# A change to a kernel

A Trainium2 kernel in raw Bass. Each change is traced through the code before it is run; then its result is given, and at the end why.

## The inputs

From the reference program:

~~~python
D_MODEL = 1024
BATCH = 1
SEQ = 512
DEPTH = 2
CTX_LEN = 256
GRID_W = 64
HEAD_DIM = 64
A_HEADS = 8
A_KV_HEADS = 2
A_WINDOW = 128
A_BLOCK = 128
B_HEADS = 8
NA_ROWS = 8
NA_COLS = 16
C_CH = 512
C_KSIZE = 31
M_HEADS = 4
M_DIM = 128
M_CHUNK = 128
N_BRANCH = 4
BRANCH_W = 512
N_EXPERTS = 16
EXPERT_FF = 1024
CAPACITY_FACTOR = 2
ROPE_BASE = 10000.0
LN_EPS = 1e-6
NEG_INF = -1e30
PROJ_SIZES = (A_HEADS * HEAD_DIM, A_KV_HEADS * HEAD_DIM, A_KV_HEADS * HEAD_DIM,
              B_HEADS * HEAD_DIM, B_HEADS * HEAD_DIM, B_HEADS * HEAD_DIM,
              2 * C_CH,
              M_HEADS * M_DIM, M_HEADS * M_DIM, M_HEADS * M_DIM, M_HEADS * M_DIM, 4 * M_HEADS)
PROJ_W = sum(PROJ_SIZES)
kernel_name = 'hybrid_dit_parallel_mixers_ec_moe'
_drawn_inputs = setup_inputs
def setup_inputs(seed: int = 0) -> dict:
    key = jax.random.key(seed)
    ks = jax.random.split(key, 40)
    f32 = jnp.float32
    D = D_MODEL
    beta = (8.0 * DEPTH) ** -0.25
    nrm = lambda k, shape, s: jax.random.normal(k, shape, f32) * s
    f_bias = jnp.linspace(3.0, 6.0, M_HEADS, dtype=f32)[None, :]
    mlstm_gate_b = jnp.concatenate([nrm(ks[10], (DEPTH, M_HEADS), 0.1), f_bias + nrm(ks[11], (DEPTH, M_HEADS), 0.1),
                                    nrm(ks[12], (DEPTH, M_HEADS), 0.1), f_bias + nrm(ks[13], (DEPTH, M_HEADS), 0.1)], axis=-1)
    return {
        'x': nrm(ks[0], (BATCH, SEQ, D), 1.0),
        'c': nrm(ks[1], (BATCH, D), 1.0),
        'ctx': nrm(ks[2], (BATCH, CTX_LEN, D), 1.0),
        'c_ctx': nrm(ks[3], (D,), 1.0),
        'w_mod': nrm(ks[4], (DEPTH, D, 6 * D), 0.5 * D ** -0.5),
        'b_mod': nrm(ks[5], (DEPTH, 6 * D), 0.02),
        'w_in': nrm(ks[6], (DEPTH, D, PROJ_W), D ** -0.5),
        'attn_sink': nrm(ks[7], (DEPTH, A_HEADS), 0.5),
        'na_rpb': nrm(ks[8], (DEPTH, B_HEADS, 2 * NA_ROWS - 1, 2 * NA_COLS - 1), 0.1),
        'conv_w': nrm(ks[9], (DEPTH, C_KSIZE, C_CH), C_KSIZE ** -0.5),
        'conv_b': nrm(ks[14], (DEPTH, C_CH), 0.02),
        'conv_ln_g': 1.0 + nrm(ks[15], (DEPTH, C_CH), 0.02),
        'conv_ln_b': nrm(ks[16], (DEPTH, C_CH), 0.02),
        'mlstm_gate_b': mlstm_gate_b,
        'w_branch': nrm(ks[17], (DEPTH, N_BRANCH, BRANCH_W, D), beta * BRANCH_W ** -0.5),
        'w_gate': nrm(ks[18], (DEPTH, D, N_BRANCH * D), D ** -0.5),
        'b_gate': nrm(ks[19], (DEPTH, N_BRANCH * D), 0.02),
        'w_out': nrm(ks[20], (DEPTH, D, D), beta * D ** -0.5),
        'ln1_g': 1.0 + nrm(ks[21], (DEPTH, D), 0.02),
        'ln1_b': nrm(ks[22], (DEPTH, D), 0.02),
        'w_router': nrm(ks[23], (DEPTH, D, N_EXPERTS), D ** -0.5),
        'w_exp_gate': nrm(ks[24], (DEPTH, N_EXPERTS, D, EXPERT_FF), D ** -0.5),
        'w_exp_up': nrm(ks[25], (DEPTH, N_EXPERTS, D, EXPERT_FF), D ** -0.5),
        'w_exp_down': nrm(ks[26], (DEPTH, N_EXPERTS, EXPERT_FF, D), beta * EXPERT_FF ** -0.5),
        'ln2_g': 1.0 + nrm(ks[27], (DEPTH, D), 0.02),
        'ln2_b': nrm(ks[28], (DEPTH, D), 0.02),
    }
def setup_inputs(seed=0):
    import zlib
    import numpy as np
    out = dict(_drawn_inputs(seed))
    spreads = {}
    factors = {'attn_sink': 64.0,
     'na_rpb': 64.0,
     'conv_b': 8.0,
     'conv_ln_g': 24.61,
     'conv_ln_b': 24.16,
     'b_gate': 8.0}
    for name, (base, spread) in spreads.items():
        noise = np.random.default_rng([zlib.crc32(name.encode()), seed]).standard_normal(out[name].shape)
        drawn = base * np.exp(spread * noise) if base else spread * noise
        out[name] = __import__('jax').numpy.asarray(drawn.astype(out[name].dtype))
    for name, factor in factors.items():
        out[name] = (out[name] * factor).astype(out[name].dtype)
    return out
~~~

## The kernel

This version passes the check below. Parts that the changes do not touch are left out, as marked.

~~~python
import concourse.bass as bass
from concourse import mybir
from contextlib import ExitStack, contextmanager
import numpy as np
P = 128
D = 1024
KD = D // P
DEPTH = 2
LAT, CTX = 512, 256
TOK = LAT + CTX
TL, TC = LAT // P, CTX // P
NT = TL + TC
# ... lines 13 to 16 left out
MU = 2 * MH
KS = 31
HALO = KS // 2
BW = 512
FB = BW // P
NBR = 4
E = 16
CAPL, CAPC = 2 * LAT // E, 2 * CTX // E
CAP = CAPL + CAPC
# ... lines 26 to 30 left out
RING = 4
TLAG, OLAG = 2, 3
NPROB, NSOFT, NTURN = 3, 5, 3
WB = 2048
QC = WB // KD
NCH = 512
# ... lines 37 to 39 left out
MV = P + 1
MOD_BLOCKS = 6 * D // QC
MOD_FIRST = 8
IN_BLOCKS = 22
EXP_BLOCKS = 12
MIX_SPLITS = IN_BLOCKS + 2 * 2 * NBR
# ... lines 46 to 53 stand in the diff
S_CONV, S_AB, S_D, S_O, S_MERGE = 0, 4, 14, 20, 22
ROPE_AT = (12, 15, 17, 19, 25, 28)
def expert_block(b):
# ... lines 57 to 61 left out
    before = sum(g < b for g in G_SPLITS)
# ... lines 63 to 69 left out
def ring_plan(l):
    def pair(g, i):
        return [("mod", layer, 2 * p + b) for layer, p in MOD_GROUPS[g][i:i + 1] for b in range(2)] if l == 0 else []
    plan = [("mod", 0, b) for b in range(MOD_FIRST)] + pair(0, 0) + pair(0, 1) if l == 0 else []
    for q in range(IN_BLOCKS):
        if q in MOD_AB:
            plan += pair(*MOD_AB[q])
        if q in MOD_D:
            plan += pair(*MOD_D[q])
# ... lines 79 to 90 stand in the diff
B_EXP = [FIRST[l] + len(PLAN[l]) for l in range(DEPTH)]
ORD = [{key: FIRST[l] + i for i, key in enumerate(PLAN[l])} for l in range(DEPTH)]
def split_block(l, q):
# ... lines 94 to 96 left out
a_max rows1_in router_in slots slots_out rows2_in acc_zero put_zero e_put e_val pair_in xg x2 x_out mod_cols modb_in mod_moved mod_stored modt_in mod_turned h_tmp h_hi h_done xhat_T
conv_glu rope_done rope_rot conv_sum conv_sq conv_sumsq a_exp a_scores a_probT a_turned a_out a_values m_cum
m_u m_uT m_cm m_cmT m_nM m_args m_rows m_scores m_arg m_keys m_weights m_wrow m_qh m_num m_mm m_kw m_state m_outer o_sig o_mm o_gated o_out
o_turned z_part p_y xn xn_hi xn_lo h2_tmp xn_T r_logits r_aff r_affT r_slotT g_out g_mm e_acc e_hid e_turned e_hH e_hL
# ... lines 101 to 103 left out
""".split()
# ... lines 105 to 111 left out
def outs_before(l, i):
    return sum(outs for _, _, _, outs in half_steps(l)[:i])
# ... lines 114 to 127 left out
class Chain:
    def __init__(self, eng, sem):
        self.eng, self.sem, self.n, self.at = eng, sem, 0, None
# ... lines 131 to 133 left out
    def wait(self, lag=0):
        self.eng.wait_ge(self.sem, self.n - lag if self.at is None else self.at + self.n - lag)
# ... lines 136 to 138 left out
        self.sem, self.before, self.now = sem, 0, 0
# ... lines 140 to 142 left out
    def at(self, v):
        return self.sem, v + self.before
    def next_layer(self):
        self.before, self.now = self.before + self.now, 0
# ... lines 147 to 152 left out
class Parts:
# ... lines 154 to 160 left out
    def by(self, b, j):
        return (self.ring_used, 1) if self.place[b, j] is None else self.early.by(1)
    def of(self, b, j):
        n = self.place[b, j]
        return (self.ring_used, b + 1) if n is None else self.early.at(n)
def build(nc, A, out):
# ... lines 167 to 171 left out
    with ctx:
# ... lines 173 to 178 left out
        def S(name, l=None):
            assert (name in LAYER_SIGNALS) == (l is not None), name
            return sems[name]
        mod_d = nc.dram_tensor("mod_d", (DEPTH, 2, 6 * D), f32, kind="Internal").ap()
        x_d = nc.dram_tensor("x_d", (NT, P, D), f32, kind="Internal").ap()
# ... lines 184 to 189 left out
        hx = ctx.enter_context(nc.sbuf_tensor("hx", [P, 2 * KD * TOK], f32r))
        area = sb("area", [P, AREA])
        consts = sb("consts", [P, 4 * P + 3 * P])
        s2T = sb("s2T", [P, KD, 2])
# ... lines 194 to 199 left out
        ps = ctx.enter_context(nc.psum_tensor("ps", [P, 8, 512], f32))
# ... lines 201 to 205 left out
        def cut(t, at, *shape):
            n = int(np.prod(shape))
            assert at + n <= t.shape[1], (at, n, t.shape)
            v = t[:, at:at + n]
            if len(shape) == 2:
                v = v.rearrange("p (a b) -> p a b", a=shape[0])
            if len(shape) == 3:
                v = v.rearrange("p (a b c) -> p a b c", a=shape[0], b=shape[1])
            return v, at + n
# ... lines 215 to 217 left out
        ys, work = area[:, 0:NBR * FB * TOK], area[:, NBR * FB * TOK:AREA]
        WORK = AREA - NBR * FB * TOK
        h_hi, h_lo, _ = parts_of(hx, 0, KD, TOK)
        xn_hi, xn_lo, _ = parts_of(hx, 0, NT, D)
        y_v = [cut(ys, i * FB * TOK, FB, TOK)[0] for i in range(NBR)]
        mod_row, o = cut(work, 0, MOD_FIRST * QC)
# ... lines 224 to 232 stand in the diff
                if runs and runs[-1][0] == layer:
                    runs[-1][3] += 1
                else:
# ... lines 236 to 238 left out
        xhat, _ = cut(ys, o, NT, D)
        htmp, _ = cut(work, 0, 2, KD, P)
# ... lines 241 to 244 left out
        vB, _ = cut(ys, 2 * FB * TOK, NT, BW)
# ... lines 246 to 259 left out
        hD, _ = cut(ys, 0, NT, BW)
# ... lines 261 to 266 left out
        lf_c, _ = cut(mcols, o2, NT, MU)
# ... lines 268 to 277 left out
        m_row, _ = cut(work, oD, 3, P)
        sig_o, _ = cut(work, oG, 2, QC)
        zT, _ = cut(work, WORK - KD * TOK, KD, TOK)
# ... lines 281 to 287 left out
        h2t, _ = cut(work, 0, 2, KD, P)
        wr, _ = cut(work, 2 * D, KD, E)
# ... lines 290 to 299 left out
        xgT, _ = cut(ys, 0, KD, E, CAP)
        acc, o = cut(work, 0, NT, D)
        pair, o = cut(work, o, 2, TOK)
# ... lines 303 to 315 left out
        rows2, _ = cut(ys, NT * D, 4, D)
# ... lines 317 to 347 left out
        class Split:
# ... lines 349 to 353 left out
            def mixers_to(self, l, end):
                key = "split" + self.which
                for q in range(state.get((key, l), 0), min(end, MIX_SPLITS)):
                    n = split_block(l, q)
                    if self.which == "hi":
                        self.eng.wait_ge(ring_in[n % RING], 16 * (n // RING + 1))
                        if q >= 2:
                            self.eng.wait_ge(ring_used, split_block(l, q - 2) + 1)
                        nc.scalar.activation(part[:, q % 2, 0, :], raw[:, n % RING, :], ACT.Copy).then_inc(S("split_h"), 1)
                    else:
                        self.eng.wait_ge(S("split_h"), l * (MIX_SPLITS + EXP_BLOCKS * E) + q + 1)
                        self.tt.tensor_tensor(part[:, q % 2, 1, :], raw[:, n % RING, :],
                                              part[:, q % 2, 0, :].bitcast(f32), ALU.subtract).then_inc(S("split_p"), 1)
                    state[key, l] = q + 1
# ... lines 368 to 376 left out
        def layer(l):
            @block.sync
            def _(sp):
# ... lines 380 to 391 left out
                def load(src, k, cols):
                    nonlocal n
                    slot_free(n)
                    dst = raw[:, n % RING, :]
                    if k:
                        dst = dst.rearrange("p (k n) -> p k n", k=k)
                        src = src[:, cols:cols + WB // k].rearrange("(k p) n -> p k n", p=P)
                    sp.dma_start(dst, src).then_inc(ring_in[n % RING], 16)
# ... lines 400 to 416 left out
                with sp.Fori(0, E // 2) as i:
                    for j in range(2 * EXP_BLOCKS):
# ... lines 419 to 424 left out
                        src = A[name][l, bass.ds(i * 2 + j // EXP_BLOCKS, 1), kh * NCH:(kh + 1) * NCH, c:c + NCH]
                        sp.dma_start(raw[:, (n0 + j) % RING, :].rearrange("p (k n) -> p k n", k=4),
                                     src.rearrange("a (k p) n -> p (a k) n", p=P)).then_inc(ring_in[(n0 + j) % RING], 16)
# ... lines 428 to 430 left out
            def _(pool):
                st = state.setdefault("pool", Stages(pool))
                load = nc.gpsimd.dma_start
                split = Split(pool, "lo")
# ... lines 435 to 438 left out
                for dst, name in ((consts[:, :], "consts"), (s2T[:, :, :], "cT"), (iotas[:, :], "iotas"))[:3 if l == 0 else 0]:
                    load(dst, A[name]).then_inc(S("const_in"), 16)
                full = tiles_out(l)
                def load_mod_bias(g):
                    if g:
                        pool.wait_ge(*S("mod_moved", 0).at(g))
                    for layer, p, i, n in mod_runs(g):
                        src = A["b_mod"][layer:layer + 1, 4 * P * p:4 * P * (p + n)].rearrange("o (q c n) -> c o q n", q=n, c=4)
                        for c in range(4):
                            load(mod_tiles(g)[32 * c:32 * c + 2, 1, i * P:(i + n) * P].rearrange("s (q n) -> s q n", q=n),
                                 src[c].to_broadcast([2, n, P])).then_inc(*S("modb_in", 0).by(16))
                def store_mod(g):
                    pool.wait_ge(*S("mod_moved", 0).at(g + 1))
                    for layer, p, i, n in mod_runs(g):
                        dst = mod_d[layer, :, 4 * P * p:4 * P * (p + n)].rearrange("s (q c n) -> c s q n", q=n, c=4)
                        for c in range(4):
                            load(dst[c], mod_tiles(g)[32 * c:32 * c + 2, 0, i * P:(i + n) * P].rearrange("s (q n) -> s q n", q=n)
                                 ).then_inc(*S("mod_stored", 0).by(16))
# ... lines 457 to 480 left out
                if l == 0:
                    load_mod_bias(0)
                nc.gpsimd.memset(cpad, 0.0).then_inc(*S("conv_zero", l).by(1))
                if l == 0:
                    store_mod(0)
                split.mixers_to(l, 1)
                st.leave()
                split.mixers_to(l, 2)
                if l == 0:
                    stored(0)
                    load_mod_bias(1)
# ... lines 492 to 494 left out
                if l == 0:
                    store_mod(1)
                    load_mod_bias(2)
                    store_mod(2)
                pool.wait_ge(*S("conv_tapped", l).at(1))
                load(yc_d[:, :, 0:full * P], yc[:, :, 0:full * P]).then_inc(*S("yc_out", l).by(16))
                split.mixers_from(l, S_D)
                split.mixers_to(l, S_D + 1)
# ... lines 503 to 505 left out
                def load_bias(i):
                    _, hh, n = head_pairs(l)[withbias[i]]
# ... lines 508 to 510 left out
                for i in range(len(withbias)):
                    if i == 2:
                        split.mixers_to(l, S_D + 2)
# ... lines 514 to 519 left out
                if l == 0:
                    load_mod_bias(3)
                split.mixers_to(l, S_O)
                if l == 0:
                    store_mod(3)
                split.mixers_to(l, S_O + 1)
# ... lines 526 to 529 left out
                split.mixers_to(l, S_O + 2)
# ... lines 531 to 535 left out
                                                ALU.mult).then_inc(*S("m_qh", l).by(1))
                st.leave()
                if l == 0:
                    load_modt(0, 2, 4)
# ... lines 540 to 545 stand in the diff
                                         A["ln1_g"][l:l + 1, :], A["ln1_b"][l:l + 1, :])):
                    load(rows1[:, v, :], src.to_broadcast([P, D])).then_inc(*S("rows1_in", l).by(16))
                load(wr, A["w_router"][l].rearrange("(k p) e -> p k e", p=P)).then_inc(*S("router_in", l).by(16))
                for t in range(full + 1):
                    if t < full:
# ... lines 551 to 554 left out
                        pool.wait_ge(*S("xn", l).at(t))
                        load(x1_d[t - 1], xt[:, (t - 1) % 2, :]).then_inc(*S("x1_out", l).by(16))
                pool.wait_ge(*S("x1_out", l).at(16 * full))
# ... lines 558 to 573 stand in the diff
                with turns(pool, E // 2) as i:
                    for j in range(2):
                        e = i * 2 + j
                        pool.wait_ge(ring_used, i * 2 * EXP_BLOCKS + (B_EXP[l] + EXP_BLOCKS * j - 4))
                        src = xgT[:, :, bass.ds(e, 1), :].rearrange("p k a c -> p k (a c)")
                        nc.gpsimd.tensor_copy(xg_hi, src).then_inc(*S("xg", l).by(1))
                        pool.drain()
                        nc.gpsimd.tensor_tensor(xg_lo, src, xg_hi.bitcast(f32), ALU.subtract
                                                ).then_inc(*S("xg", l).by(1))
                        pool.wait_ge(*S("e_put", l).at(i * 2 + j + 1))
                        for v in range(2):
                            load(pair[0:CAPL, v, 0:LAT], slot_d[l, v, bass.ds(e, 1), 0:LAT].to_broadcast([CAPL, LAT])
                                 ).then_inc(*S("pair_in", l).by(16))
                            if full == NT:
                                load(pair[CAPL:CAP, v, LAT:TOK],
# ... lines 589 to 596 left out
                for v, src in enumerate((mod_d[l, 0:1, 5 * D:6 * D], mod_d[l, 1:2, 5 * D:6 * D],
                                         A["ln2_g"][l:l + 1, :], A["ln2_b"][l:l + 1, :])):
                    load(rows2[:, v, :], src.to_broadcast([P, D])).then_inc(*S("rows2_in", l).by(16))
# ... lines 600 to 602 left out
                for t in range(full):
                    pool.wait_ge(*S("x2", l).at(t + 1))
                    dst = x_d[t] if l < DEPTH - 1 else out[0, t * P:(t + 1) * P, :]
                    load(dst, x2v[:, t, :]).then_inc(*S("x_out", l).by(16))
# ... lines 607 to 610 left out
            def _(pe):
                st = state.setdefault("pe", Stages(pe))
                mm = nc.tensor.matmul
# ... lines 614 to 629 left out
                def passes(dst, pairs):
                    for i, (a, b) in enumerate(pairs):
                        last = mm(dst, a, b, start=i == 0, stop=i == len(pairs) - 1)
                    return last
                def feature_major(bank, w, c, toks):
                    for a, b, bk in toks:
                        last = passes(ps[:, bank + bk, 0:b - a],
# ... lines 637 to 639 left out
                def token_major(dst, w, c0, c1, t):
                    return passes(dst, [(h[:, k, t * P:(t + 1) * P], w[u][:, k, c0:c1]) for k in range(KD)
                                        for h, u in ((h_hi, 0), (h_hi, 1), (h_lo, 0))])
                full = tiles_out(l)
                even = [(0, TOK // 2, 0), (TOK // 2, TOK, 1)]
# ... lines 645 to 651 stand in the diff
                            last = mm(ps[32 * c:32 * c + 2, MOD_BANKS[g], i * P:(i + 1) * P], s2T[:, k, :],
                                      ws[c // 2][:, k, c % 2 * P:(c % 2 + 1) * P], start=k == 0, stop=k == KD - 1)
                            if k == KD - 1 and c % 2:
                                last.then_inc(ring_used, 1)
                def turn_modt(rows):
                    pe.wait_ge(*S("modt_in", l).at(2 * rows))
                    nc.tensor.transpose(ps[:, 4, 0:rows], modt[0:rows, :], ident[0:rows, 0:rows]
                                        ).then_inc(*S("mod_turned", l).by(1))
                if l == 0:
                    for c in range(MOD_FIRST):
                        w = take()
                        passes(psf[0:2, c * QC:(c + 1) * QC], [(s2T[:, k, :], w[:, k, :]) for k in range(KD)]).then_inc(ring_used, 1)
# ... lines 664 to 673 left out
                for t in range(NT):
# ... lines 675 to 680 left out
                    if l == 0 and t < 2:
                        mod_pair(0, t)
# ... lines 683 to 693 left out
                def project(name, groups, done, depth, between={}, ahead={}):
                    pa = group_parts(name, l, groups)
                    block, w = None, None
                    for g, (b, j, _, kind, what, _) in enumerate(groups):
# ... lines 698 to 705 left out
                        bank = 2 * (g % depth)
                        if kind == "f":
                            last = feature_major(bank, w, j * P, some if what[0] == "q" else even)
                        else:
                            last = token_major(ps[:, bank, 0:P + 4 * MH] if what == "vA" else ps[:, bank, 0:QC],
                                               w, 0, P + 4 * MH if what == "vA" else QC, j)
                        last.then_inc(*pa.by(ORD[l]["in", b], j))
                def rope(j):
# ... lines 714 to 718 left out
                    src = y_v[0][:, j, 0:LAT] if j < FB else kA[:, j - FB, 0:LAT]
                    mm(ps[:, 6, :], rot, src, start=True, stop=True).then_inc(*S("rope_rot", l).by(1))
                project("ab_part", AB_GROUPS, S("ab_out", l), 3,
                        {0: lambda: pe.wait_ge(*S("conv_glu", l).at(3)), 2: lambda: pe.wait_ge(*S("conv_glu", l).at(4)),
                         **{ROPE_AT[j]: lambda j=j: rope(j) for j in range(6)}},
                        {} if l else {b: lambda at=at: mod_pair(*at) for b, at in MOD_AB.items()})
                st.leave()
                us, gs = head_pairs(l), turn_groups(l)
                def values(w):
                    u, b0, nb = gs[w]
                    kind, hh, t = us[u]
                    tiles = key_tiles(kind, t)
                    pe.wait_ge(*S("a_probT", l).at(w + 1))
                    if b0 == 0 and u >= 2:
                        pe.wait_ge(*S("a_out", l).at(u - 1))
                    for b in range(b0, b0 + nb):
                        for h2 in range(2):
                            c = hh // 2 * HD if kind == "A" else (2 * hh + h2) * HD
                            v = (vA if kind == "A" else vB)[:, tiles[b], c:c + HD]
                            last = mm(ps[h2 * HD:(h2 + 1) * HD, 6 + u % 2, 0:P], v,
                                      probT[:, w % NTURN, (2 * (b - b0) + h2) * P:(2 * (b - b0) + h2 + 1) * P],
                                      start=b == 0, stop=b == len(tiles) - 1)
                    last.then_inc(*S("a_values", l).by(1))
# ... lines 742 to 793 left out
                mm(ps[:, 1, 0:NT * MU], ones, lf_c[:, :, :], start=True, stop=True).then_inc(*S("m_cum", l).by(1))
# ... lines 795 to 800 left out
                mm(ps[:, 3, 2 * nr:3 * nr], ones[0:nr, :], m_row[0:nr, 2, 0:nr], start=True, stop=True).then_inc(*S("m_cmT", l).by(1))
# ... lines 802 to 804 left out
                def front(i):
                    j, d, ch, outs = hs[i]
                    c, io = slice(ch * P, (ch + 1) * P), outs_before(l, i)
                    if outs:
# ... lines 809 to 817 left out
                        for q in range(MH):
                            last = mm(ps[:, 2 + io % 2, q * P:(q + 1) * P], kD[:, q, c], y_v[3][:, q, c], start=True, stop=True)
# ... lines 820 to 827 left out
                for i, (j, d, ch, outs) in enumerate(hs):
                    if i + 1 < len(hs):
                        front(i + 1)
                    if outs:
# ... lines 832 to 838 left out
                        for q in range(MH):
                            dst = ps[:, 4 + q // 2, q % 2 * MV:(q % 2 + 1) * MV]
                            last = mm(dst, m_pt[:, io % 2, q, :], vD[:, ch, q, :], start=True, stop=j == 0)
                            if j:
                                last = mm(dst, m_qw[:, io % 2, q, :], cst[:, d * MH + q, :], start=False, stop=True)
                        last.then_inc(*S("m_mm", l).by(1))
                    if i < last_state:
# ... lines 846 to 848 left out
                        for q in range(MH):
                            last = mm(ps[:, 6 + q // 2, q % 2 * MV:(q % 2 + 1) * MV], m_kt[:, i % 2, q, :], vD[:, ch, q, :],
# ... lines 851 to 878 left out
                for it in range(2 * NBR):
                    i = BRANCHES[it % NBR]
                    if it == NBR - 1:
                        pe.wait_ge(*S("ya_in", l).at(16))
                    wb = None
                    for j in range(FB):
                        if j % 2 == 0:
                            wg = take_split()
                        if g >= 2:
                            pe.wait_ge(*S("z_part", l).at(g - 1))
                        feature_major(4 * (g % 2), wg, j % 2 * P, some).then_inc(*pa.by(*gate_part(l, it, j)))
                        if wb is None:
# ... lines 891 to 902 stand in the diff
                for t in range(full + 2):
                    if t < full:
                        if t >= 2:
# ... lines 906 to 918 left out
                    if t >= 2:
                        pe.wait_ge(*S("h2_tmp", l).at(t - 1))
                        if t == 2:
                            pe.wait_ge(*S("router_in", l).at(16))
                        passes(ps[:, 6, (t - 2) * E:(t - 1) * E], [(h2t[:, t % 2, k, :], wr[:, k, :]) for k in range(KD)]
# ... lines 924 to 940 stand in the diff
                last.then_inc(*S("r_slotT", l).by(1))
                st.leave()
                g = 0
# ... lines 944 to 969 left out
                with turns(pe, E // 2) as i:
                    for j in range(2):
                        pe.wait_ge(*S("xg", l).at(i * 4 + 2 * j + 2))
                        for b in range(EXP_BLOCKS):
# ... lines 974 to 980 left out
                            if b < 8:
                                bank, (x_hi, x_lo) = b // 2, (xg_hi, xg_lo)
                            else:
                                bank, (x_hi, x_lo) = 5 + b % 2, (hd_hi, hd_lo)
# ... lines 985 to 988 left out
                            for a, (x, y) in enumerate(pairs):
                                last = mm(ps[0:CAP, bank, :], x, y, start=kh == 0 and a == 0, stop=kh == 1 and a == len(pairs) - 1)
# ... lines 991 to 1007 left out
            def _(act):
# ... lines 1009 to 1011 left out
                split = Split(act, "hi")
                if l == 0:
                    act.wait_ge(S("const_in"), 48)
                    fn(s2T[:, :, :], s2T[:, :, :], ACT.Silu).then_inc(S("silu"), 1)
# ... lines 1016 to 1052 left out
                def copies(name, groups, done, depth, between={}):
                    pa = group_parts(name, l, groups)
                    for g, (b, j, count, _, what, idx) in enumerate(groups):
# ... lines 1056 to 1060 left out
                        bank = 2 * (g % depth)
# ... lines 1062 to 1071 left out
                        else:
                            dst = {"qA": y_v[0], "kA": kA, "qB": y_v[1], "kB": kB, "qD": y_v[3], "kD": kD}[what]
# ... lines 1074 to 1174 left out
                for it in range(2 * NBR):
                    for j in range(FB):
                        act.wait_ge(*pa.of(*gate_part(l, it, j)))
                        if g >= 2:
                            act.wait_ge(*S("z_part", l).at(g - 1))
                        col = it // NBR * FB + j
                        bank, bcol = 4 * (g % 2), mgate_b[:, BRANCHES[it % NBR], col:col + 1]
# ... lines 1182 to 1208 left out
                for k in range(KD):
                    for grp in range(3 if ctx_out else 2):
                        act.wait_ge(*S("g_mm", l).at(g + 1))
                        s = grp // 2
                        dst = xgT[:, k, 8 * grp:8 * grp + 8, 0:CAPL] if grp < 2 else xgT[:, k, :, CAPL:CAP]
# ... lines 1214 to 1221 left out
                def hi(i, s):
                    act.wait_ge(ring_in[(r0 + s) % RING], i * (16 * body // RING) + 16 * ((r0 + s) // RING + 1))
                    act.wait_ge(ring_used, i * body + (r0 + s - 2))
                    src = raw[:, (r0 + s) % RING, :].rearrange("p (k n) -> p k n", k=4)
                    fn(expert_part(s, 0), src, ACT.Copy).then_inc(S("split_h"), 1)
# ... lines 1227 to 1261 left out
            def _(dve):
# ... lines 1263 to 1272 left out
                def result(bank, v):
                    if ctx_out:
                        return ps[:, bank:bank + 2, 0:TOK // 2], even(v)
                    return ps[:, bank, :], v[:, 0:LAT]
                def standardise(src, dst, sf, var, std, count):
                    for half in range(2):
                        own(V.bn_stats(sf[:, 6 * half:6 * half + 6], src[:, half * 512:(half + 1) * 512]))
# ... lines 1280 to 1282 left out
                    V.tensor_scalar(sf[:, 14:15], sf[:, 13:14], EPS, None, ALU.add).then_inc(*var.by(1))
# ... lines 1284 to 1286 left out
                    return V.tensor_scalar(dst, src, sf[:, 12:13], sf[:, 16:17], ALU.subtract, ALU.mult)
# ... lines 1288 to 1292 left out
                    own(standardise(xall[:, t, :], xhat[:, t, :], stat[:, t % 2, :], S("var", l), S("std", l), t + 1))
                def move_mod(g):
                    banks = mod_tiles(g)
                    dve.wait_ge(ring_used, max(ORD[0]["mod", layer, 2 * p + 1] for layer, p in MOD_GROUPS[g]) + 1)
                    dve.wait_ge(*S("modb_in", 0).at(64 * sum(len(mod_runs(k)) for k in range(g + 1))))
                    if g:
                        dve.wait_ge(*S("mod_stored", 0).at(64 * sum(len(mod_runs(k)) for k in range(g))))
                    w = len(MOD_GROUPS[g]) * P
                    for c in range(4):
                        r = slice(32 * c, 32 * c + 2)
                        last = V.tensor_tensor(banks[r, 0, 0:w], ps[r, MOD_BANKS[g], 0:w], banks[r, 1, 0:w], ALU.add)
                    last.then_inc(*S("mod_moved", 0).by(1))
                def take_modt(v0, v1):
                    dve.wait_ge(*S("mod_turned", l).at(1))
                    for v in range(v0, v1):
                        V.tensor_scalar(modc[:, v, :, :].rearrange("p k s -> p s k"),
                                        ps[:, 4, (v - v0) * 2 * KD:(v - v0 + 1) * 2 * KD].rearrange("p (s k) -> p s k", s=2),
                                        float(v % 2), None, ALU.add)
                if l == 0:
                    dve.wait_ge(*S("mod_bias", l).at(16))
                    for c in range(0, MOD_FIRST, 2):
                        dve.wait_ge(ring_used, c + 2)
                        V.tensor_tensor(mod_row[0:2, c * QC:(c + 2) * QC], psf[0:2, c * QC:(c + 2) * QC],
                                        mod_bias[0:2, c * QC:(c + 2) * QC], ALU.add).then_inc(*S("mod_row", l).by(1))
                    dve.wait_ge(*S("mod_cols", l).at(1))
                    for v in range(2):
                        src = ps[:, 4, v * 2 * KD:(v + 1) * 2 * KD].rearrange("p (k s) -> p k s", k=KD)
                        V.tensor_scalar(modc[:, v, :, :], src, float(v % 2), None, ALU.add)
# ... lines 1321 to 1323 left out
                for u in range(NT):
                    if l == 0 and u == 1:
                        move_mod(0)
# ... lines 1327 to 1331 left out
                split = Split(dve, "lo", V)
                segs = [(0, 0, LAT), (LSEG, LAT, CTX)] if ctx_out else [(0, 0, LAT)]
                chains = 2 * len(segs)
                taps = [(tap, j, src, dst, size) for c in range(2) for tap in range(KS) for j in (2 * c, 2 * c + 1)
                        for src, dst, size in segs]
# ... lines 1337 to 1344 left out
                def convolve(count):
                    for _ in range(min(count, len(taps))):
                        tap, j, src, dst, size = taps.pop(0)
                        y = yc[:, j, dst:dst + size]
                        x = cpad[:, j, src + tap:src + tap + size]
                        if tap == 0:
                            if j % 2 == 0 and dst == 0:
                                dve.wait_ge(*S("conv_glu", l).at(j + 2))
                            own(V.tensor_scalar(y, x, conv_c[:, j, 0:1], conv_c[:, j, KS:KS + 1], ALU.mult, ALU.add))
                        else:
                            own.wait(chains - 1)
                            own(V.scalar_tensor_tensor(y, x, conv_c[:, j, tap:tap + 1], y, ALU.mult, ALU.add))
                dve.wait_ge(*S("conv_zero", l).at(1))
                split.mixers_from(l, 2)
                split.mixers_to(l, 3)
                glu(0)
                glu(1)
                split.mixers_to(l, 4)
                convolve(16)
                split.mixers_to(l, S_AB + 1)
# ... lines 1365 to 1369 left out
                split.mixers_to(l, S_AB + 2)
# ... lines 1371 to 1398 left out
                for s in range(len(us) + OLAG):
                    if s < len(us):
# ... lines 1401 to 1410 left out
                        for h2 in range(2):
                            row = prob[:, s % NPROB * 2 + h2, :]
                            floor = sink_b[:, 2 * hh + h2:2 * hh + h2 + 1] if kind == "A" else NEG
                            if nl:
                                o = P if t == 0 else 0
                                add = band[:, o:o + nl] if kind == "A" else bias[:, 2 * (i % 2) + h2, :]
# ... lines 1417 to 1468 left out
                for j in range(FB):
                    p_, y = result(6, y_v[2][:, j, :])
                    V.scalar_tensor_tensor(y, p_, -1.0 / BW, y, ALU.mult, ALU.add).then_inc(*S("conv_cent", l).by(1))
# ... lines 1472 to 1475 left out
                V.tensor_scalar(y, p_, 1.0 / BW, EPS, ALU.mult, ALU.add).then_inc(*S("conv_var", l).by(1))
# ... lines 1477 to 1544 left out
                def carry(i):
                    j, d, ch, _ = hs[i]
# ... lines 1547 to 1553 left out
                    for q in range(MH):
                        u, o = d * MH + q, q % 2 * MV
                        last = V.scalar_tensor_tensor(cst[:, u, :], cst[:, u, :], ex_c[:, 0, j, u:u + 1],
                                                      ps[:, 6 + q // 2, o:o + MV], ALU.mult, ALU.add)
# ... lines 1558 to 1560 left out
                def divide(i):
# ... lines 1562 to 1580 left out
                    for q in range(MH):
                        h = hD[:, ch, q * P:(q + 1) * P]
                        last = V.scalar_tensor_tensor(h, num[:, q // 2, q % 2, 0:P], den[:, 2, q:q + 1], h, ALU.mult, ALU.add)
# ... lines 1584 to 1611 left out
                for it in range(2 * NBR):
                    if l == 0 and it == NBR:
                        dve.wait_ge(*S("mod_stored", 0).at(64 * sum(len(mod_runs(k)) for k in range(4))))
                    for j in range(FB):
                        dve.wait_ge(*S("z_gate", l).at(g + 1))
                        dve.wait_ge(*pa.of(ORD[l]["branch", it], j))
                        p_, s_ = result(4 * (g % 2) + 2, mg_s[:, g % 2, :])
                        z = zT[:, it // NBR * FB + j, :]
                        if it % NBR == 0:
                            V.tensor_tensor(even(z) if ctx_out else z[:, 0:LAT], p_, s_, ALU.mult).then_inc(*S("z_part", l).by(1))
                        else:
                            t_ = mg_t[:, g % 2, :]
                            V.tensor_tensor(even(t_) if ctx_out else t_[:, 0:LAT], p_, s_, ALU.mult
                                            ).then_inc(*S("z_part", l).by(1))
                            dve.wait_ge(*S("z_part", l).at(g + 1))
# ... lines 1627 to 1632 stand in the diff
                def affine(x, row_g, row_b, done):
                    own(V.tensor_tensor(x, x, row_g, ALU.mult))
                    own.wait()
                    done(V.tensor_tensor(x, x, row_b, ALU.add))
                for t in range(full + 1):
                    if t < full:
# ... lines 1639 to 1645 left out
                        own(V.scalar_tensor_tensor(x, x, ALPHA, tmp, ALU.mult, ALU.add))
# ... lines 1647 to 1671 left out
                own(V.tensor_reduce(rsm[:, 1, 0:full], af, AX, ALU.add))
# ... lines 1673 to 1680 left out
                for a, b, cap in ((0, LAT, CAPL), (LAT, TOK, CAPC))[:2 if ctx_out else 1]:
                    for _ in range(cap // 8):
# ... lines 1683 to 1688 left out
                for a, b in ((0, LAT), (LAT, TOK))[:2 if ctx_out else 1]:
                    own(V.tensor_tensor_scan(took[0:E, a:b], left[0:E, a:b], left[0:E, a:b], 0.0, ALU.add, ALU.max))
# ... lines 1691 to 1693 left out
                V.tensor_scalar(slotR[0:E, 0:nt], took[0:E, 0:nt], -1.0, None, ALU.add).then_inc(*S("slots", l).by(1))
# ... lines 1695 to 1697 left out
                for t in range(full):
# ... lines 1699 to 1702 left out
                    for dst, e0, ne in picks:
                        V.tensor_tensor(dst, slot_row[:, 0:cap].unsqueeze(1).to_broadcast([P, ne, cap]),
                                        slotT[:, t, e0:e0 + ne].unsqueeze(2).to_broadcast([P, ne, cap]), ALU.is_equal)
                st.leave()
# ... lines 1707 to 1714 stand in the diff
                r0e = B_EXP[l]
                h0 = l * (MIX_SPLITS + EXP_BLOCKS * E) + MIX_SPLITS
                ncomb = 2 * full
                body = 2 * EXP_BLOCKS
                def rest(i, s):
                    dve.wait_ge(S("split_h"), i * body + (h0 + s + 1))
                    src = raw[:, (r0e + s) % RING, :].rearrange("p (k n) -> p k n", k=4)
                    V.tensor_tensor(expert_part(s, 1), src, expert_part(s, 0).bitcast(f32), ALU.subtract
                                    ).then_inc(S("split_v"), 1)
                def add(c, base):
                    dve.wait_ge(*S("e_comb", l).at(base + (c + 2)))
                    a = acc[:, c % full, c // full * NCH:(c // full + 1) * NCH]
                    V.tensor_tensor(a, a, ps[:, scatter_bank(c, ncomb), :], ALU.add).then_inc(*S("e_acc", l).by(1))
                def turn(i, final):
                    for s in range(body):
# ... lines 1730 to 1738 left out
                        for c in scatters(b, ncomb):
                            add(c, i * 2 * ncomb + ncomb * j)
                        sets = ((0, LAT, slice(0, CAPL)), (LAT, TOK, slice(CAPL, CAP)))[:2 if ctx_out else 1]
                        if b == 9:
                            dve.wait_ge(*S("pair_in", l).at(i * 32 * nload + 16 * nload * (j + 1)))
                            for a, z, r in sets:
                                last = V.scalar_tensor_tensor(vscr[r, a:z], pair[r, 0, a:z], slot_col[r, :], pair[r, 1, a:z],
                                                              ALU.is_equal, ALU.mult, accum_out=val[r, 0:1])
                            last.then_inc(*S("e_val", l).by(1))
                        if b == 10:
                            dve.wait_ge(*S("e_comb", l).at(i * 2 * ncomb + (ncomb * (j + 1) + 1)))
                            for a, z, r in sets:
                                last = V.tensor_scalar(put[r, a:z], pair[r, 0, a:z], slot_col[r, :], None, ALU.is_equal)
# ... lines 1752 to 1780 left out
                for c in range(ncomb):
                    add(c, E * ncomb)
# ... lines 1783 to 1796 left out
        for l in range(DEPTH):
            layer(l)
            for sem in sems.values():
# ... lines 1800 to 1867 left out
~~~

## The check

Each version is built for the chip and then run in the instruction-level simulator with its race detector on. The run must end, and the outputs must be finite and agree with the reference within bounds. A version can fail by a data race, a semaphore race, a deadlock, NaN or inf, wrong values, a read of memory that it has not written, or a refusal by the build. The simulator fills memory that was never written with NaN and refuses most reads of bytes that still belong to an earlier tile.

## Change 1, to the kernel above

~~~diff
--- before.py
+++ after.py
@@ -46,8 +46,8 @@
 G_SPLITS = (5,)
 AHEAD = 2
 MOD_GROUPS = (((0, 4), (0, 5)), ((0, 6), (0, 7), (0, 8), (0, 9)), ((0, 10), (0, 11), (1, 0)),
-              ((1, 1), (1, 2), (1, 3), (1, 4)), ((1, 5), (1, 6), (1, 7), (1, 8)), ((1, 9), (1, 10), (1, 11)))
-MOD_BANKS = (4, 7, 7, 4, 7, 5)
+              ((1, 1), (1, 2), (1, 3), (1, 4)), ((1, 5),), ((1, 6),), ((1, 7),), ((1, 8), (1, 9), (1, 10), (1, 11)))
+MOD_BANKS = (4, 7, 7, 4, 3, 3, 3, 7)
 NG, NV = len(G_SPLITS), EXP_BLOCKS - len(G_SPLITS)
 BRANCHES = (1, 2, 3, 0)
 IN_ORDER = (10, 11, 12, 13, *range(10), *range(14, 22))
@@ -79,12 +79,14 @@
         plan.append(("in", q))
     for it in range(2 * NBR):
         plan += [("gate", it, 0), ("gate", it, 1), ("branch", it)]
+        if it in MOD_MERGE:
+            plan += pair(MOD_MERGE[it], 0)
     plan += [("out", c) for c in range(4)]
-    for g in (4, 5):
-        for i in range(len(MOD_GROUPS[g])):
-            plan += pair(g, i)
+    for i in range(4):
+        plan += pair(7, i)
     return plan
 MOD_AB = {5: (1, 0), 6: (1, 1), 7: (1, 2), 8: (1, 3), 9: (2, 0), 10: (2, 1), 11: (2, 2)}
+MOD_MERGE = {1: 4, 3: 5, 5: 6}
 MOD_D = {15: (3, 0), 16: (3, 1), 17: (3, 2), 18: (3, 3)}
 PLAN = [ring_plan(l) for l in range(DEPTH)]
 FIRST = [sum(len(p) for p in PLAN[:l]) + l * EXP_BLOCKS * E for l in range(DEPTH)]
@@ -224,9 +226,10 @@
         mod_bias, _ = cut(work, o, MOD_FIRST * QC)
         mod_ab, _ = cut(ys, 3 * FB * TOK - 8 * P, 2, 4 * P)
         mod_w, o = cut(work, WORK - 8 * P, 2, 4 * P)
+        mod_merge, _ = cut(work, 4 * TOK, 2, 4 * P)
         modt, _ = cut(work, WORK - 8 * P, P)
         def mod_tiles(g):
-            return mod_ab if g in (1, 2) else mod_w
+            return mod_ab if g in (1, 2) else mod_merge if g in MOD_MERGE.values() else mod_w
         def mod_runs(g):
             runs = []
             for i, (layer, p) in enumerate(MOD_GROUPS[g]):
@@ -540,6 +543,13 @@
                 split.mixers_to(l, S_MERGE + 1)
                 st.leave()
                 load(ys[:, 0:FB * TOK], ya_d).then_inc(*S("ya_in", l).by(16))
+                if l == 0:
+                    load_mod_bias(4)
+                    for it, g in MOD_MERGE.items():
+                        split.mixers_to(l, S_MERGE + 2 * it + 4)
+                        store_mod(g)
+                        if g + 1 in MOD_MERGE.values():
+                            load_mod_bias(g + 1)
                 split.mixers_to(l, MIX_SPLITS)
                 st.leave()
                 for v, src in enumerate((mod_d[l, 0:1, 2 * D:3 * D], mod_d[l, 1:2, 2 * D:3 * D],
@@ -558,16 +568,14 @@
                 st.leave()
                 nc.gpsimd.memset(acc, 0.0).then_inc(*S("acc_zero", l).by(1))
                 if l == 0:
-                    load_mod_bias(4)
+                    load_mod_bias(7)
                 pool.wait_ge(*S("slots", l).at(1))
                 for v, row in enumerate((slotR, affR)):
                     load(slot_d[l, v, :, 0:full * P], row[0:E, 0:full * P]).then_inc(*S("slots_out", l).by(16))
                 pool.wait_ge(*S("slots_out", l).at(32))
                 st.leave()
                 if l == 0:
-                    store_mod(4)
-                    load_mod_bias(5)
-                    store_mod(5)
+                    store_mod(7)
                 st.leave()
                 r0 = B_EXP[l]
                 h0 = l * (MIX_SPLITS + EXP_BLOCKS * E) + MIX_SPLITS
@@ -645,7 +653,7 @@
                 some = even if full == NT else [(0, LAT, 0)]
                 def mod_pair(g, i):
                     if g and i == 0:
-                        pe.wait_ge(*S("mod_moved", 0).at(min(g, 4)))
+                        pe.wait_ge(*S("mod_moved", 0).at(g))
                     ws = [take(), take()]
                     for k in range(KD):
                         for c in range(4):
@@ -891,12 +899,17 @@
                             m_ = ORD[l]["branch", it]
                             pe.wait_ge(ring_in[m_ % RING], 16 * (m_ // RING + 1))
                             wb = raw[:, m_ % RING, :].rearrange("p (k n) -> p k n", k=FB)
+                        if l == 0 and j == 0 and it - 1 in MOD_MERGE:
+                            pe.wait_ge(*S("mod_moved", 0).at(MOD_MERGE[it - 1] + 1))
                         for a, b, bk in some:
                             last = passes(ps[:, 4 * (g % 2) + 2 + bk, 0:b - a],
                                           [(wb[:, k, j * P:(j + 1) * P], y_v[i][:, k, a:b]) for k in range(FB)])
                         last.then_inc(*pa.by(ORD[l]["branch", it], j))
                         g += 1
                     n += 1
+                    if l == 0 and it in MOD_MERGE:
+                        pe.wait_ge(*S("z_part", l).at(g - 1))
+                        mod_pair(MOD_MERGE[it], 0)
                 st.leave()
                 op = out_parts(l)
                 ws = [take() for _ in range(4)]
@@ -924,17 +937,15 @@
                                ).then_inc(*S("r_logits", l).by(1))
                 st.leave()
                 if l == 0:
-                    mod_pair(4, 0)
-                    mod_pair(4, 1)
+                    mod_pair(7, 0)
+                    mod_pair(7, 1)
                 pe.wait_ge(*S("r_aff", l).at(1))
                 for t in range(full):
                     last = nc.tensor.transpose(psf[0:E, 2 * 512 + t * P:2 * 512 + (t + 1) * P], aff[:, t, :], ident)
                 last.then_inc(*S("r_affT", l).by(1))
                 if l == 0:
-                    mod_pair(4, 2)
-                    mod_pair(4, 3)
-                    for i in range(3):
-                        mod_pair(5, i)
+                    mod_pair(7, 2)
+                    mod_pair(7, 3)
                 pe.wait_ge(*S("slots", l).at(1))
                 for t in range(full):
                     last = nc.tensor.transpose(ps[:, 4, t * E:(t + 1) * E], slotR[0:E, t * P:(t + 1) * P], ident[0:E, 0:E])
@@ -1627,6 +1638,8 @@
                             own.wait()
                             own(V.tensor_tensor(z[:, 0:nt], z[:, 0:nt], t_[:, 0:nt], ALU.add))
                         g += 1
+                    if l == 0 and it in MOD_MERGE:
+                        move_mod(MOD_MERGE[it])
                 st.leave()
                 op = out_parts(l)
                 dve.wait_ge(*S("rows1_in", l).at(64))
@@ -1707,8 +1720,7 @@
                 if not ctx_out:
                     V.memset(xgT[:, :, :, CAPL:CAP], 0.0)
                 else:
-                    move_mod(4)
-                    move_mod(5)
+                    move_mod(7)
                 st.leave()
                 m = CAP if ctx_out else CAPL
                 nload = 4 if ctx_out else 2
~~~

### Trace

1. Hunks in order.
 - `MOD_GROUPS` goes from 6 to 8 groups. Groups 4, 5 and 6 hold one pair each, and group 7 holds four. `MOD_BANKS` gives banks 3, 3, 3, 7.
 - `ring_plan` puts those pairs after `("branch", 1)`, `3` and `5`. The tail keeps four pairs.
 - `mod_merge` is new, at `work` 4*768 = 3072 to 4096. `mod_tiles` returns it for groups 4 to 6.
 - Pool loads biases and stores inside the merge. The later part handles only group 7.
 - `mod_pair` waits for `at(g)`.
 - PE gets a `mod_moved` wait before branch writes, and `mod_pair` after its 1, 3, 5 behind `z_part`.
 - PE's router part uses group 7.
 - DVE calls `move_mod` after its 1, 3, 5.
 - DVE's late part calls `move_mod(7)`.

2. Are ring numbers intact? The old tail held (4+3)*2 = 14 mod blocks. Now 3*2 + 4*2 = 14, so `B_EXP` stays the same. PE takes gate a, gate b and branch c, does `n += 1`, then `ws = [take(), take()]` gets d and e, in plan order. `MOD_MERGE` is defined before `PLAN` calls `ring_plan`. The body of `split_block` is left out. The numbering holds as far as printed.

3. Is bank 3 free at `mod_pair(4, 0)`? After it=1, g is 8. Group 6 (even) wrote banks 0 to 3 and group 7 wrote banks 4 to 7. `z_part` at 7 means groups 0 to 6 have been read from PSUM by DVE. Groups 5 and 6 of the mod list follow at g=16 and g=24, with waits at 15 and 23. Each leaves only the odd set of banks active, so bank 3 is idle.

4. Does the next branch matmul destroy the sums? At it=2, j=0 the gate matmuls go to banks 0 and 1. Banks 2 and 3 are written only after `mod_moved` reaches `MOD_MERGE[1] + 1` = 5, which `move_mod(4)` raises. The values for it=4 and it=6 are 6 and 7. One pair per group means one start per quadrant of the bank. The four c values lie in different quadrants, so no start clears another's bits.

5. Can PE, DVE and Pool block one another? `move_mod(4)` needs `ring_used` past e, the biases of groups 0 to 4, and the stores of groups 0 to 3. Pool issues `load_mod_bias(4)` before the loop, behind `mod_moved` at 4. Then `mixers_to(22+2+4=28)` does q up to 27, the gates of its 0 to 2. Split 26 needs q 24 consumed and 27 needs q 25 consumed, both inside it=1. Block f (gate 0 of it=2) is loaded into b's slot and the next into c's, and neither needs d or e consumed. So Pool reaches `store_mod(4)` and DVE frees PE. For it=3 the end is 32: q 30 and 31 need 28 and 29. For it=5 the end is 36, q 34 and 35. The last two come from `mixers_to(l, MIX_SPLITS)` = 38. No cycle.

6. Is reuse of `mod_merge` between groups ordered? Rows 1: `load_mod_bias(5)` waits for `mod_moved` at 5, after DVE read the old biases. Rows 0: `move_mod(5)` waits for `mod_stored` over groups 0 to 4 (runs 1,1,2,1,1 = 6, value 384). Both are full counts. `move_mod(6)` waits over groups 0 to 5, 448. Ordered.

7. Does `mod_merge` overlap the merge's own buffers? `zT` starts at `WORK - 6144`, so 4096 must not exceed it, which needs WORK of 10240. The value of AREA and the place of `mg_s`, `mg_t` and `mgate_b` are left out. Four TOK rows for `mg_s` and `mg_t` would end at 3072. Not decided by printed lines.

8. Who waits for the last store from `mod_merge`? `store_mod(6)` issues four DMAs reading `mod_merge[..., 0, ...]` and raising `mod_stored`. Pool then does `mixers_to`, `st.leave()`, the rows1 and router loads, the x1 stores with `pool.wait_ge(*S("x1_out", l).at(16 * full))`, `st.leave()`, and `nc.gpsimd.memset(acc, 0.0)`. `acc` is `cut(work, 0, NT, D)`, floats 0 to 6144, which covers 3072 to 4096 on all partitions. The first later printed wait on `mod_stored` that includes group 6 is in `move_mod(7)` on DVE, after slots, hence after the memset.

9. Might something else order it? The `x1_out` wait counts other DMAs. The Trainium skill's DMA page says two DMAs through the same queue are not ordered in completion, and the orderer is the completion semaphore. Does `st.leave()` include it? Its class is left out. Evidence: group 3 is stored from `mod_w` before several `st.leave()` calls, yet DVE still carries `if l == 0 and it == NBR:` with a wait on `mod_stored` for `range(4)` before writing `zT` over those bytes. That wait would be needless if leaving a stage waited for stores. Nothing of the kind was added for group 6.

10. `load_mod_bias(7)` writes `mod_w` where group 4 used to, behind `mod_moved` at 7, after the out projection has read `zT`. Pairs 0 to 3 go to bank 7 around the `r_aff` transposes, the bank old group 4 used. `mod_pair(7, 0)` waits at 7, met in the merge. `move_mod(7)` adds 512 columns, all four pairs. This closes. The wait before layer 1 reads `mod_d` is left out; total runs rise from 7 to 9, so it must follow `MOD_GROUPS`.

11. Weighing: the banks, ring and handshakes hold. The one open access is the DMA read of `mod_merge` for group 6 against later writes of `work` at 3072 to 4096, certainly the `acc` memset and perhaps out-stage buffers earlier. No printed wait orders them, and the race detector would be expected to report it. Some left-out line, or `st.leave()` itself, could still close it. The forecast is a data race, with moderate confidence.

Verdict before the run: it fails with a data race (chance of passing: 42 in 100).

### Result

The version passed the check.

## Why change 1 passed

A near version failed with a data race:

~~~text
PsumBankConflict: PSUM bank conflict (core 0): PE WRITE(ps) and the earlier Activation READ(ps) both use PSUM bank 0, partitions 0-31, and nothing orders them: the earlier instruction is Activation instruction #569 and engine PE is only synchronized with Activation instructions through #567.
Prior Instruction I-9892 : ACT Activation wait:S[z_part]>=5 out=[dt.float32@area_set+12288:[[23072, 128], [1, 768]]] in=[dt.float32@ps_set:[[4096, 128], [512, 2], [1, 384]], dt.float32@mgate_b_set+18:[[32, 128], [1, 1]], 1, 0] func=ActivationFunctionType.Sigmoid  update:S[z_gate]++1
[cut]
~~~

From that version to this one (the hunks that bear on the fault; 8 others are left out):

~~~diff
--- before.py
+++ after.py
@@ -47,6 +47,6 @@
 AHEAD = 2
 MOD_GROUPS = (((0, 4), (0, 5)), ((0, 6), (0, 7), (0, 8), (0, 9)), ((0, 10), (0, 11), (1, 0)),
-              ((1, 1), (1, 2), (1, 3), (1, 4)), ((1, 5), (1, 6), (1, 7)), ((1, 8), (1, 9), (1, 10), (1, 11)))
-MOD_BANKS = (4, 7, 7, 4, None, 7)
+              ((1, 1), (1, 2), (1, 3), (1, 4)), ((1, 5),), ((1, 6),), ((1, 7),), ((1, 8), (1, 9), (1, 10), (1, 11)))
+MOD_BANKS = (4, 7, 7, 4, 3, 3, 3, 7)
 NG, NV = len(G_SPLITS), EXP_BLOCKS - len(G_SPLITS)
 BRANCHES = (1, 2, 3, 0)
@@ -230,7 +230,5 @@
         modt, _ = cut(work, WORK - 8 * P, P)
         def mod_tiles(g):
-            return mod_ab if g in (1, 2) else mod_merge if g == 4 else mod_w
-        def mod_place(g, i):
-            return (i, 3 * P) if MOD_BANKS[g] is None else (MOD_BANKS[g], i * P)
+            return mod_ab if g in (1, 2) else mod_merge if g in MOD_MERGE.values() else mod_w
         def mod_runs(g):
             runs = []
@@ -654,9 +655,8 @@
                     if g and i == 0:
                         pe.wait_ge(*S("mod_moved", 0).at(g))
-                    bank, col = mod_place(g, i)
                     ws = [take(), take()]
                     for k in range(KD):
                         for c in range(4):
-                            last = mm(ps[32 * c:32 * c + 2, bank, col:col + P], s2T[:, k, :],
+                            last = mm(ps[32 * c:32 * c + 2, MOD_BANKS[g], i * P:(i + 1) * P], s2T[:, k, :],
                                       ws[c // 2][:, k, c % 2 * P:(c % 2 + 1) * P], start=k == 0, stop=k == KD - 1)
                             if k == KD - 1 and c % 2:
@@ -900,4 +900,6 @@
                             pe.wait_ge(ring_in[m_ % RING], 16 * (m_ // RING + 1))
                             wb = raw[:, m_ % RING, :].rearrange("p (k n) -> p k n", k=FB)
+                        if l == 0 and j == 0 and it - 1 in MOD_MERGE:
+                            pe.wait_ge(*S("mod_moved", 0).at(MOD_MERGE[it - 1] + 1))
                         for a, b, bk in some:
                             last = passes(ps[:, 4 * (g % 2) + 2 + bk, 0:b - a],
@@ -907,5 +909,6 @@
                     n += 1
                     if l == 0 and it in MOD_MERGE:
-                        mod_pair(4, MOD_MERGE.index(it))
+                        pe.wait_ge(*S("z_part", l).at(g - 1))
+                        mod_pair(MOD_MERGE[it], 0)
                 st.leave()
                 op = out_parts(l)
@@ -1639,6 +1639,6 @@
                             own(V.tensor_tensor(z[:, 0:nt], z[:, 0:nt], t_[:, 0:nt], ALU.add))
                         g += 1
-                    if l == 0 and it == 6:
-                        move_mod(4)
+                    if l == 0 and it in MOD_MERGE:
+                        move_mod(MOD_MERGE[it])
                 st.leave()
                 op = out_parts(l)
~~~

The place most likely to break is PSUM between branches. In the near version `mod_place` sent the first pair to bank 0, columns 384 to 511, straight after it=1. The last printed PE wait on `z_part` there, at g-1 for g=7, is 6, which covers groups 0 to 5. The message's Sigmoid waits for `S[z_part]>=5`, so it is group 6. It reads banks 0 and 1, columns 0 to 383. Disjoint columns do not help: the PSUM page's rule, and the message, go by bank and 32-partition quadrant.

The passing version adds `pe.wait_ge(*S("z_part", l).at(g - 1))` with g=8, so 7. DVE has then read group 6's banks 2 and 3, after waiting for `z_gate`, which ACT's read raises. The pair now uses bank 3. Group 7 holds banks 4 to 7, and group 8's gate matmuls use 0 and 1. Group 8's branch matmuls first wait for `mod_moved` at `MOD_MERGE[it - 1] + 1` = 5, which `move_mod(4)` raises after it=1. At it=3 and 5, g is 16 and 24, again even, so the same holds. The near run shows only the bank 0 conflict. Dropping the `mod_moved` wait alone is not run.

On a chip. No chip run of this version is shown, and a pass in the simulator leaves that open.

The trace in hindsight. The forecast was wrong. Step 9, in dismissing the `x1_out` wait, and step 11, in saying that no printed wait orders the accesses, went wrong about `store_mod(6)` and the memset of `acc`; the facts listed in step 8 stand. The store only reads `mod_merge`, and the Pool queue later issues the x1 stores, whose full count is awaited by `pool.wait_ge(*S("x1_out", l).at(16 * full))`. The DMA page says that SWDGE posts on all 16 engines whatever the shape, and that when a later descriptor in one queue of one DMA engine completes, an earlier one there has finished reading. Step 9 cited only the half about completion order. On DVE, `dve.wait_ge(*S("rows1_in", l).at(64))` does the same before the out stage's later writes. Whether the detector credits this order or an unprinted line is not shown.

Step 9's inference that DVE's wait for `range(4)` would otherwise be needless was also unsound: a wait in passing code may be redundant. Step 7 stayed rightly open on the code it had, since `AREA` is not printed there. The near version's message gives `area` a row of 23072 and places the Sigmoid's output at 12288, the start of `work`. If `AREA` is unchanged, `WORK` is 10784 and `zT` starts at 4640, above `mod_merge`; the places of `mg_t` and `mgate_b` within or outside `work` are still not settled by printed code. The counts of steps 2 to 6 hold.

To carry over. When a matmul is slipped between double-buffered PSUM groups, list per bank and quadrant the last reader that each wait covers. Before calling a buffer's reuse after a Pool DMA read unordered, look for an awaited full count of a later DMA on that same queue.
